# A change to a kernel

A Trainium2 kernel in Tile. Each change is traced through the code before it is run; then its result is given, and at the end why.

## The inputs

From the reference program:

~~~python
D_MODEL = 2048
BATCH = 1
SEQ = 256
DEPTH = 1
CHUNK = 64
Q_BLOCK = 128
EPS = 1e-6
ROPE_THETA = 10000.0
RET_HEADS = 8
RET_QK_DIM = 128
RET_V_DIM = 256
RET_QK_W = RET_HEADS * RET_QK_DIM
RET_V_W = RET_HEADS * RET_V_DIM
MLA_HEADS = 16
Q_LORA = 512
KV_LORA = 512
QK_NOPE = 128
QK_ROPE = 64
V_HEAD = 128
MLA_QK_DIM = QK_NOPE + QK_ROPE
MLA_V_W = MLA_HEADS * V_HEAD
D_FF = 4 * D_MODEL
IN_SPLITS = (RET_QK_W, RET_QK_W, RET_V_W, RET_V_W, Q_LORA, KV_LORA, QK_ROPE, D_MODEL, D_MODEL)
N_IN = sum(IN_SPLITS)
kernel_name = "hybrid_retention_mla_gated_encoder"
_drawn_inputs = setup_inputs
def setup_inputs(seed: int = 0) -> dict:
    key = jax.random.key(seed)
    ks = jax.random.split(key, 20)
    f32 = jnp.float32
    def nrm(k, shape, fan_in):
        return jax.random.normal(k, shape, f32) * (fan_in ** -0.5)
    def gain(k, shape):
        return 1.0 + 0.02 * jax.random.normal(k, shape, f32)
    x = jax.random.normal(ks[0], (BATCH, SEQ, D_MODEL), f32)
    start = jax.random.randint(ks[1], (BATCH, 1), 0, 4096, dtype=jnp.int32)
    positions = (start + jnp.arange(SEQ, dtype=jnp.int32)[None, :]).astype(jnp.int32)
    return {
        "x": x,
        "positions": positions,
        "norm_mix_g": gain(ks[2], (DEPTH, D_MODEL)),
        "w_in": nrm(ks[3], (DEPTH, D_MODEL, N_IN), D_MODEL),
        "ret_norm_g": gain(ks[4], (DEPTH, RET_V_W)),
        "w_ret_o": nrm(ks[5], (DEPTH, RET_V_W, D_MODEL), RET_V_W),
        "q_a_norm_g": gain(ks[6], (DEPTH, Q_LORA)),
        "w_q_b": nrm(ks[7], (DEPTH, Q_LORA, MLA_HEADS * MLA_QK_DIM), Q_LORA),
        "kv_a_norm_g": gain(ks[8], (DEPTH, KV_LORA)),
        "w_kv_b": nrm(ks[9], (DEPTH, KV_LORA, MLA_HEADS * (QK_NOPE + V_HEAD)), KV_LORA),
        "w_mla_o": nrm(ks[10], (DEPTH, MLA_V_W, D_MODEL), MLA_V_W),
        "w_out": nrm(ks[11], (DEPTH, D_MODEL, D_MODEL), D_MODEL),
        "norm_mlp_g": gain(ks[12], (DEPTH, D_MODEL)),
        "w_up": nrm(ks[13], (DEPTH, D_MODEL, D_FF), D_MODEL),
        "w_down": nrm(ks[14], (DEPTH, D_FF, D_MODEL), D_FF),
        "norm_f_g": gain(ks[15], (D_MODEL,)),
    }
def setup_inputs(seed=0):
    import zlib
    import numpy as np
    out = dict(_drawn_inputs(seed))
    spreads = {}
    factors = {'norm_mix_g': 3.887,
     'ret_norm_g': 22.912,
     'q_a_norm_g': 24.533,
     'kv_a_norm_g': 26.908,
     'norm_mlp_g': 12.366,
     'norm_f_g': 20.905}
    for name, (base, spread) in spreads.items():
        noise = np.random.default_rng([zlib.crc32(name.encode()), seed]).standard_normal(out[name].shape)
        drawn = base * np.exp(spread * noise) if base else spread * noise
        out[name] = __import__('jax').numpy.asarray(drawn.astype(out[name].dtype))
    for name, factor in factors.items():
        out[name] = (out[name] * factor).astype(out[name].dtype)
    return out
~~~

## The kernel

This version passes the check below. Parts that the changes do not touch are left out, as marked.

~~~python
import math
from contextlib import ExitStack
import numpy as np
import concourse.bass as bass
import concourse.bacc as bacc
import concourse.tile as tile
from concourse import mybir
from concourse._compat import with_exitstack
from concourse.bass_utils import run_bass_kernel_spmd
F32 = mybir.dt.float32
F32R = mybir.dt.float32r
BF16 = mybir.dt.bfloat16
# ... lines 13 to 15 left out
P = 128
S = 256
D = 2048
KT = D // P
LORA = 512
LT = LORA // P
RH = 8
MH = 16
CHUNK = 64
DFF = 8192
FT = DFF // P
SU = 3
SJ = KT // 2
ST = SU * 1024 // P
EARLY, LATE = 3, 2
AHEAD = 4
PAIRED = 6
MAKE = 7, 2 * EARLY + 18
SUMS = (4, 7, 10), (0, 1, 2)
MANUAL = {getattr(mybir.EngineType, n) for n in ('Activation', 'DVE', 'PE', 'SP', 'Pool')}
SSF = 68
DP = FT // 2
# ... lines 38 to 44 stand in the diff
EPS = 1e-6
QK_SCALE = float(192.0 ** -0.5)
LOWEST = -3.4e38
WARM = 8
MASKED = -3.0e38
MAGIC = 12582912.0
INV_2PI = float(np.float32(1.0 / (2.0 * math.pi)))
C1 = 6.25
C2 = 17.0 / 512.0
C3 = float(np.float32(2.0 * math.pi - C1 - C2))
PI_F = 3.1415925
V_MIX, V_RET, V_QA, V_KV, V_MLP, V_INV = 0, 16, 32, 36, 40, 56
N_VEC = 60
FIRSTS = 6
LEAD = S + FIRSTS * P
C_ID, C_MASK = 0, 128
# ... lines 61 to 91 left out
def block_kernel(ctx: ExitStack, tc: tile.TileContext, A):
    nc = tc.nc
    V, SC, G, PE = nc.vector, nc.scalar, nc.gpsimd, nc.tensor
    act = ctx.enter_context(tc.tile_pool(name="act", bufs=6))
    wp = ctx.enter_context(tc.tile_pool(name="wp", bufs=3))
    cp = ctx.enter_context(tc.tile_pool(name="cp", bufs=1))
    pmm = ctx.enter_context(tc.tile_pool(name="pmm", bufs=4, space=bass.MemoryType.PSUM))
    pat = ctx.enter_context(tc.tile_pool(name="pat", bufs=4, space=bass.MemoryType.PSUM))
    def big(name, dt=F32, shape=(P, KT, S)):
        return act.tile(list(shape), dt, tag="act16", name=name)
    class Pair:
        def __init__(self, name):
            self.t = [big(f"{name}{i}", F32R, (P, KT // 2, 2, S)) for i in range(2)]
        def both(self, k):
            return self.t[k // 8][:, k % 8].rearrange("p j n -> p (j n)")
        def hi(self, k, sl=slice(None)):
            return self.t[k // 8][:, k % 8, 0, sl]
        def lo(self, k, sl=slice(None)):
# ... lines 110 to 113 left out
    class Lora:
        def __init__(self, t):
            self.t = t
        def both(self, k):
            return self.t[:, k].rearrange("p j n -> p (j n)")
        def hi(self, k, sl=slice(None)):
            return self.t[:, k, 0, sl]
        def lo(self, k, sl=slice(None)):
            return self.t[:, k, 1, sl]
    def mmps(name):
        return pmm.tile([P, 512], F32, tag="mm", name=name)
    def atps(name):
        return pat.tile([P, 512], F32, tag="at", name=name)
    uid = [0]
    def wtile(kind, shape):
        uid[0] += 1
        dt, bufs = (F32, 5) if kind == "raw" else (F32R, 4)
        return wp.tile(shape, dt, tag=kind, bufs=bufs, name=f"{kind}{uid[0]}")
    def weights(src, shape, into=None):
        raw = wtile("raw", shape)
        hi, lo = into or (wtile(kind, shape) for kind in ("hi", "lo"))
        load = nc.sync.dma_start(raw, src)
        if uid[0] < 40:
            tc.keep_in_program_order(load)
        SC.copy(hi, raw)
        V.tensor_tensor(out=lo, in0=raw, in1=hi.bitcast(F32), op=ALU.subtract)
        return hi, lo
    HK = KT // 2
# ... lines 142 to 151 left out
    def t_unit(out, src, x):
        ws = [weights(src[:, half * HK : (half + 1) * HK], [P, HK, P]) for half in range(2)]
        for half, w in enumerate(ws):
            t_pass1(out, w, x, half * HK, HK, half == 0)
        for half, w in enumerate(ws):
            t_pass2(out, w, x, half * HK, HK, half == 1)
    def lora_pair(src, x, spare=False):
        hi, lo = weights(src, [P, 2, LT, P])
# ... lines 160 to 172 left out
    def n_tile(out, w, x, t, k0, nk, start, stop):
        ts = slice(t * P, (t + 1) * P)
        for k in range(nk):
            PE.matmul(out, x.hi(k0 + k, ts), w[0][:, k], start=start and k == 0, stop=False)
            PE.matmul(out, x.lo(k0 + k, ts), w[0][:, k], start=False, stop=False)
        for k in range(nk):
            PE.matmul(out, x.hi(k0 + k, ts), w[1][:, k], start=False, stop=stop and k == nk - 1)
    PRODUCTS = ((3, 0, 0), (4, 0, 1), (2, 1, 0), (5, 1, 1), (6, 2, 0), (1, 2, 1), (7, 3, 0))
    def combine(pair, j, o, pool=None):
# ... lines 182 to 188 left out
            x, q = wtile("raw", [P, n, 2, 2, P]), wtile("raw", [P, n, 4, P])
        hi, lo = pair.span(2 * j, 2 * n)
# ... lines 191 to 196 left out
        V.tensor_tensor(out=a2, in0=a11, in1=a12, op=ALU.subtract)
        V.tensor_tensor(out=a5, in0=a11, in1=a21, op=ALU.subtract)
        yield
        V.tensor_tensor(out=a6, in0=a2, in1=a21, op=ALU.subtract)
        V.tensor_tensor(out=a4, in0=a6, in1=a22, op=ALU.add)
        yield
        split(o[:, :, 0], o[:, :, 1], q)
    class Combos:
        FORM = {2: 0, 5: 1, 6: 2, 4: 3}
        RAW = {1: (1, 0), 3: (0, 1), 7: (1, 1)}
        def __init__(self, name, pair):
            self.name, self.pair, self.t = name, pair, []
# ... lines 209 to 221 left out
    def rings(pool, more, sraw, forms, big=None):
        slot[0] = -1
        env.update(pool=pool, more=more, sraw=sraw, forms=forms, big=big)
    def pair(shape):
        pool, more = env["pool"], env["more"]
        slot[0] += 1
        if slot[0] % (4 + more) < 4:
            return [wtile(kind, shape) for kind in ("hi", "lo")]
        if env["big"]:
            t = env["big"][:, slot[0] % (4 + more) - 4]
            n = math.prod(shape[1:])
            return [t[:, i, :n].rearrange("p (a b) -> p a b", a=shape[1]) for i in range(2)]
        return [
            pool.tile(shape, F32R, tag=f"more{kind}", bufs=more, name=f"more{kind}{uid[0]}_{slot[0]}")
            for kind in ("hi", "lo")
        ]
    class Step:
        def __init__(self, qs, src, x, j, between, end):
            self.qs, self.src, self.x, self.j, self.between, self.end = qs, src, x, j, between, end
            self.ws = {}
        def load(self, part):
            if part:
                return
            self.rb = wtile("raw", [P, 2, 512])
            if env["sraw"]:
                self.ra = env["pool"].tile([P, 2, 512], F32, tag="sraw", bufs=2, name=f"sraw{uid[0]}")
            else:
                self.ra = wtile("raw", [P, 2, 512])
            nc.sync.dma_start(self.ra, self.src[:, :2])
            nc.sync.dma_start(self.rb, self.src[:, 2:])
            forms = env["forms"]
            self.fa, self.fb = (forms[:, (2 * self.j + i) % forms.shape[1]] for i in range(2))
        def prep(self, part):
            if part == 0:
                V.tensor_tensor(
                    out=self.fa, in0=self.rb[:, 1:].to_broadcast([P, 2, 512]), in1=self.ra, op=ALU.add
                )
                self.middle()
            r = (self.ra, self.fa, self.fb, self.rb[:, :1])[part]
            hi, lo = pair([P, r.shape[1], 512])
            split(hi, lo, r)
            self.ws[part] = hi, lo
            if part == 0:
                V.tensor_tensor(out=self.fb[:, 0], in0=self.fa[:, 0], in1=self.ra[:, 1], op=ALU.add)
                V.tensor_tensor(out=self.fb[:, 1], in0=self.fb[:, 0], in1=self.rb[:, 0], op=ALU.add)
        def middle(self):
            pass
        def mm(self, part):
            if part == 0 and self.j == 0:
                self.qs.update({f: (mmps if f in (3, 4, 2, 5) else atps)(f"zs{uid[0]}{f}") for f in (3, 4, 2, 5, 6, 1, 7)})
            if part == 1:
                self.between()
            hi, lo = self.ws.pop(part)
            first, last = self.j == 0, self.j == SJ - 1
            for f, i, o in PRODUCTS:
                if i == part:
                    ah, al = self.x.get(f, self.j)
                    q = self.qs[f]
                    PE.matmul(q, ah, hi[:, o], start=first, stop=False)
                    PE.matmul(q, al, hi[:, o], start=False, stop=False)
                    PE.matmul(q, ah, lo[:, o], start=False, stop=last)
            if part == 3 and last:
# ... lines 284 to 298 stand in the diff
            self.left[f] -= 1
            q, (ah, al), (wh, wl) = self.q[f], a, w
            PE.matmul(q, ah, wh, start=start, stop=False)
            PE.matmul(q, ah, wl, start=False, stop=False)
            PE.matmul(q, al, wh, start=False, stop=self.left[f] == 0)
    class Tokens:
        def __init__(self, pair, j, sets):
            self.pair, self.j, self.sets = pair, j, sets
        def load(self):
            pass
        mix = prep = cut = load
        def block(self, k, t):
            ts = slice(t * P, (t + 1) * P)
            return self.pair.hi(2 * self.j + k, ts), self.pair.lo(2 * self.j + k, ts)
        def get(self, f):
            if f in Combos.RAW:
                return self.block(*Combos.RAW[f])
            c = self.sets[:, self.j]
            return c[:, 0, Combos.FORM[f]], c[:, 1, Combos.FORM[f]]
    class Eight:
        def __init__(self, banks, src, h, into=None):
            self.banks, self.src, self.h, self.into, self.raw, self.ws = banks, src, h, into, {}, {}
        def load(self, part):
            if part == 0:
                self.h.load()
            self.raw[part] = wtile("raw", [P, 2, 512])
            nc.sync.dma_start(self.raw[part], self.src[:, 1:3] if part else self.src[:, 0::3])
        def prep(self, part):
            if part == 0:
                self.h.prep()
            if self.into:
                if part == 0:
                    self.over = big(f"over{uid[0]}", F32R, (P, 2, 2, 2, 512))
                hi, lo = self.over[:, part, 0], self.over[:, part, 1]
            else:
                hi, lo = pair([P, 2, 512])
            split(hi, lo, self.raw.pop(part))
            self.ws[part] = hi, lo
        def add(self, part, t, c):
            hi, lo = self.ws[part]
            i = c if part else 1 - c
            self.banks.add(ROLE[t, c], self.h.block(part, t), (hi[:, i], lo[:, i]))
        def mm(self, part):
            for t in range(2):
                for c in range(2):
                    self.add(part, t, c)
            self.ws.pop(part)
            self.after(part)
        def after(self, part):
            pass
    class Seven(Step):
        def __init__(self, banks, src, h, n, end=None):
            super().__init__(None, src, None, n, None, end)
            self.banks, self.h = banks, h
        def load(self, part):
            if part == 0:
                self.h.load()
            super().load(part)
        def prep(self, part):
            if part == 0:
                self.h.mix()
                self.h.prep()
            super().prep(part)
        def middle(self):
            self.h.cut()
        def mm(self, part):
            hi, lo = self.ws.pop(part)
            for f, i, o in PRODUCTS:
                if i == part:
                    self.banks.add(f, self.h.get(f), (hi[:, o], lo[:, o]))
            if part == 3 and self.end:
                self.end()
    def partial(banks, tmp):
        q = banks.q
        def tt(o, a, b, op):
            V.tensor_tensor(out=o, in0=a, in1=b, op=op)
        t3, e, f, q5 = (tmp[:, i] for i in range(4))
        banks.rest = {(0, 0): q5, (0, 1): e, (1, 0): f, (1, 1): t3}
        SC.copy(t3, q[3])
        tt(e, q[6], t3, ALU.add)
        SC.copy(q5, q[5])
        tt(f, q[2], e, ALU.subtract)
        yield
        tt(e, e, q5, ALU.subtract)
        tt(q5, q5, f, ALU.add)
        yield
    later = []
    def soon(n):
        for entry in list(later):
            entry[0] -= 1
            if entry[0] < 0:
                later.remove(entry)
                entry[1]()
    def stream(parts, after):
        loaded = prepped = 0
        for n, (it, h) in enumerate(parts):
            ahead = AHEAD if n else 2
            while loaded < min(len(parts), n + ahead + 3):
                parts[loaded][0].load(parts[loaded][1])
                loaded += 1
            while prepped < min(len(parts), n + ahead + 1):
                parts[prepped][0].prep(parts[prepped][1])
                prepped += 1
# ... lines 402 to 411 stand in the diff
                later.extend([d if late else 2 * d + 1, lambda: next(sums)] for d in range(2))
            def last(part, banks=banks, half=half):
# ... lines 414 to 420 stand in the diff
                if m in at[half]:
                    j = s.pop(0)
                    st = Seven(banks, src[half, j], Tokens(x, j, sets), count, end if m == max(at[half]) else None)
                    parts += [(st, h) for h in range(4)]
                    count += 1
                else:
# ... lines 427 to 432 stand in the diff
        t3, e, f, q5 = (tmp[:, i] for i in range(4))
        c11, c12, c21, c22 = (out[:, t, c] for t in range(2) for c in range(2))
        def tt(eng, o, a, b, op=ALU.add):
            eng.tensor_tensor(out=o, in0=a, in1=b, op=op)
        SC.copy(t3, qs[3])
        tt(V, e, qs[6], t3)
        SC.copy(q5, qs[5])
        tt(V, f, qs[2], e, ALU.subtract)
        SC.copy(c12, qs[1])
        tt(V, c21, qs[4], f)
        SC.copy(c22, qs[7])
        tt(V, c11, q5, f)
        yield
        tt(V, e, e, q5, ALU.subtract)
        yield
        tt(V, c12, c12, e)
        yield
        tt(V, c22, c22, t3)
        yield
    def join(out, ps):
        t = rope_pool.tile([P, S], F32, tag="join", bufs=2, name="join")
        SC.copy(t, ps[:, S:])
        V.tensor_tensor(out=out, in0=ps[:, :S], in1=t, op=ALU.add)
    def joined(ps):
        t = rope_pool.tile([P, S], F32, tag="val", bufs=2, name="val")
        join(t, ps)
        return t
    def split(hi, lo, val, scale=None):
        if scale is None:
            SC.copy(hi, val)
            V.tensor_tensor(out=lo, in0=val, in1=hi.bitcast(F32), op=ALU.subtract)
        else:
            SC.activation(hi, val, AF.Copy, scale=scale)
            V.scalar_tensor_tensor(
                lo, in0=val, scalar=scale, in1=hi.bitcast(F32), op0=ALU.mult, op1=ALU.subtract
            )
# ... lines 469 to 477 left out
    rope_pool = rctx.enter_context(tc.tile_pool(name="rope", bufs=2))
# ... lines 479 to 481 left out
    for _ in range(WARM):
        PE.matmul(spin, cold[:, :P], cold, start=True, stop=True)
    xctx = ExitStack()
    xcp = xctx.enter_context(tc.tile_pool(name="xcp", bufs=1))
    xc = xcp.tile([P, 3, 2, 4, P], F32R, name="xc")
# ... lines 487 to 490 left out
        PE.matmul(out, sh, mh, start=start, stop=False)
        PE.matmul(out, sh, ml, start=False, stop=False)
        PE.matmul(out, sl, mh, start=False, stop=stop)
# ... lines 494 to 500 left out
    ident = con[:, C_ID : C_ID + P]
# ... lines 502 to 506 left out
        t = lead0[:, N_VEC:] if k == 0 else wtile("raw", [P, LEAD])
        d = N_VEC + k * LEAD
        cuts = {0: (-N_VEC, S, S + 3 * P, LEAD), 1: (0, S + 3 * P, LEAD)}.get(k, (0, LEAD))
        for c0, c1 in zip(cuts, cuts[1:]):
# ... lines 511 to 515 left out
        elif k in (7, 11):
# ... lines 517 to 520 left out
        hi, lo = (wtile(kind, [P, FIRSTS * P]) for kind in ("hi", "lo"))
# ... lines 522 to 529 left out
    vec = cp.tile([P, N_VEC], F32, name="vec")
# ... lines 531 to 537 left out
        for _ in range(2):
# ... lines 539 to 543 left out
        V.scalar_tensor_tensor(kk, in0=ang, scalar=-1.0, in1=ang, op0=ALU.mult, op1=ALU.max)
# ... lines 545 to 548 left out
    def rms(out, ss, n, width):
        V.tensor_scalar(out, ss, 1.0 / n, EPS, op0=ALU.mult, op1=ALU.add)
        G.tensor_tensor(out=out, in0=out, in1=negh[:, :width], op=ALU.pow)
# ... lines 552 to 554 left out
    rx = cp.tile([P, 2], F32, name="rx")
# ... lines 556 to 562 left out
    rxb = rope_pool.tile([P, S], F32, tag="rxb", bufs=1, name="rxb")
    V.tensor_copy(rxb, pb[:, :S])
    tabs = []
    def table(j):
# ... lines 567 to 572 left out
        tc.keep_in_program_order(SC.activation(sin, ang, AF.Sin, scale=sgn))
        tc.keep_in_program_order(SC.activation(cos, kk, AF.Sin, scale=-1.0, bias=halfpi))
# ... lines 575 to 577 left out
        tabs.append((cos, sin))
    table(0)
    table(1)
    def rope(out, ps, cos, sin, step):
        n = ps.shape[1]
        tmp = rope_pool.tile([P, n, S], F32, tag="rope", bufs=1, name="rope")
        cos, sin = (t.rearrange("p (o n) -> p o n", o=1) for t in (cos, sin))
        for d in range(0, P, step):
            s = d + step if (d // step) % 2 == 0 else d - step
            V.tensor_tensor(
                out=tmp[d : d + step],
                in0=ps[s : s + step],
                in1=sin[s : s + step].to_broadcast([step, n, S]),
                op=ALU.mult,
            )
        V.tensor_tensor(out=out, in0=ps, in1=cos.to_broadcast([P, n, S]), op=ALU.mult)
        V.tensor_tensor(out=out, in0=out, in1=tmp, op=ALU.add)
    qk = big("qk", shape=(P, 2, RH, S))
    class Turned:
        def __init__(self, u):
            self.u, self.raw, self.ws = u, {}, {}
        def load(self, part):
            self.raw[part] = wtile("raw", [P, HK, P])
            nc.sync.dma_start(self.raw[part], A["w_rqk"][self.u][:, part * HK : (part + 1) * HK])
        def prep(self, part):
            hi, lo = pair([P, HK, P])
            split(hi, lo, self.raw.pop(part))
            self.ws[part] = hi, lo
        def mm(self, part):
            if part == 0:
                self.ps = atps(f"qk{self.u}")
            w = self.ws.pop(part)
            t_pass1(self.ps, w, x, part * HK, HK, part == 0)
            t_pass2(self.ps, w, x, part * HK, HK, part == 1)
            if part:
                h, i = divmod(self.u, 2)
                if i == 0:
                    vals[h] = rope_pool.tile([P, 2, S], F32, tag="val", bufs=2, name=f"val{h}")
                join(vals[h][:, i], self.ps)
                if i:
                    later.append([1, lambda: rope(qk[:, :, h], vals.pop(h), *tabs[0], 64)])
    vals = {}
# ... lines 620 to 626 stand in the diff
    def run(parts, after=lambda n: None):
        with tc.manual_schedule(engines=MANUAL):
            stream(parts, after)
            while later:
                soon(0)
    def room(name, more, sraw, big=None):
        ctx = ExitStack()
        pool = ctx.enter_context(tc.tile_pool(name=name, bufs=1))
        tmp = pool.tile([P, 4, 512], F32, name=f"{name}sums")
        rings(pool, more, sraw, pool.tile([P, 2, 2, 512], F32, name=f"{name}forms"), big)
        return ctx, pool, tmp
    spare = big("sparea", F32R, (P, 2, 2, 1024))
    sums = big("sumsa", shape=(P, 8, 512))
    tmp = sums[:, :4]
    rings(None, 2, False, sums[:, 4:].rearrange("p (a b) n -> p a b n", a=2), spare)
    parts = [(t, h) for t in map(Turned, range(FIRSTS, 2 * RH)) for h in range(2)]
    making = iter([])
    def after(n):
        nonlocal making
        if n in XC:
            i = 2 * XC.index(n)
            making = combine(x, i, xc[:, i : min(i + 2, 3)], ip)
        next(making, None)
        if n in EARLIES:
            h = EARLIES.index(n)
            rope(qk[:, :, h], early[:, 2 * h : 2 * h + 2], *tabs[0], 64)
    run(product(parts, "rv", A["w_rv"], x, xc, tmp, SEVEN["rv"], tokens(rv, AF.Copy), range(KP)), after)
    ictx.close()
    ry = Pair("ry")
    def n_cols(name, src, x, c, between=()):
        pss = [mmps(f"{name}{c}{t}") for t in range(2)]
        todo = iter(between)
        for kq in range(4):
            n_unit(pss, src[4 * c + kq], x, 4 * kq, 4, kq == 0, kq == 3)
            fn = next(todo, None)
# ... lines 662 to 664 left out
    with tc.tile_pool(name="rp", bufs=1) as rp:
        dec = rp.tile([P, RH, 256], F32, name="dec")
        nc.sync.dma_start(dec, A["dec"])
        preps, sgs, sds, ons = {}, {}, {}, {}
        def ret_gates():
            for g in range(RH // 2):
                pss = [mmps(f"rg{g}{t}") for t in range(2)]
                for kq in range(4):
                    for kh in range(2):
                        src = A["w_rg"][4 * g + kq][:, 2 * kh : 2 * kh + 2]
# ... lines 675 to 690 left out
        def ret_scores(h):
            q, k = qk[:, 0, h], qk[:, 1, h]
            qs, ks, _ = preps[h]
# ... lines 694 to 702 left out
        def ret_values(h):
# ... lines 704 to 718 left out
            V.tensor_scalar(rs, mv[:, :, 1], EPS, None, op0=ALU.add)
            G.tensor_tensor(out=rs, in0=rs, in1=negh, op=ALU.pow)
            for t in range(2):
                V.tensor_scalar(
# ... lines 723 to 727 left out
                    op1=ALU.mult,
                )
            ons[h] = on
        def ret_out(h):
            on = ons.pop(h)
            sg = sgs[h // 2][:, :, h % 2 * S : h % 2 * S + S]
            V.tensor_tensor(out=on, in0=on, in1=sg, op=ALU.mult)
            pT = atps(f"rt{h}")
            for j in range(2):
                for t in range(2):
                    o = j * S + t * P
                    PE.transpose(pT[:, o : o + P], on[:, t, j * P : (j + 1) * P], ident)
            for j in range(2):
                e = 2 * h + j
                split(ry.hi(e), ry.lo(e), pT[:, j * S : (j + 1) * S], scale=vec[:, V_RET + e : V_RET + e + 1])
        ret_prep(0)
        gates = ret_gates()
        for h in range(RH):
            next(gates)
            next(gates)
            ret_scores(h)
            if h + 1 < RH:
                ret_prep(h + 1)
            if h > 1:
                ret_out(h - 2)
            next(gates)
            next(gates)
            ret_values(h)
        spare = big("spare", F32R, (P, 2, 2, 1024))
        m1 = big("m1", shape=(P, 2, D))
        ret_out(RH - 2)
# ... lines 759 to 769 stand in the diff
        if n == 20:
            making = combine(ry, 0, yc[:, :2], kp)
        elif n == 32 and yc.shape[1] > 2:
# ... lines 773 to 859 stand in the diff
        heads, probs, outs = {}, {}, {}
        vkp = big("vkp", F32R, (P, 8, 512))
        kcross = vkp[:, 4].rearrange("p (j n) -> p j n", j=2)
        kround = vkp[:, 7].rearrange("p (j n) -> p j n", j=2)
        kfull = mp.tile([P, 2, P], F32, name="kfull")
        G.memset(kfull, 0.0)
        sides = [slice(64 * j, 64 * j + 64) for j in range(2)]
        for j, b in enumerate(sides):
            V.tensor_copy(kfull[b, j], kpe[b, :P])
            SC.copy(kround[b, j], kpe[b])
            SC.copy(kcross[b, 1 - j], kpe[b])
        for j, b in enumerate(sides):
            other = sides[1 - j]
            for t in range(2):
                SC.copy(kround[other, j, t * P : (t + 1) * P], kfull[other, j])
            V.tensor_tensor(out=kcross[b, j], in0=kpe[b], in1=kround[b, j].bitcast(F32), op=ALU.subtract)
        def mla_scores(h):
# ... lines 877 to 879 left out
            pS = atps(f"ms{h}")
            PE.matmul(pS[:, :P], q0, k0, start=True, stop=False)
            PE.matmul(pS[:, :P], pe0[:, :P], kfull[:, j], start=False, stop=True)
            mm3(pS[:, P:384], (qs[:, 0], qs[:, 1]), (ks[:, 0], ks[:, 1]), stop=False)
            PE.matmul(pS[:, P:384], ps[:, j], kcross[:, j], start=False, stop=False)
            PE.matmul(pS[:, P:384], ps[:, j], kround[:, j], start=False, stop=True)
            pr = mp.tile([P, 384], F32, tag="pr", bufs=3, name=f"pr{h}")
            mx = mp.tile([P, 32], F32, tag="mx", bufs=4, name=f"mx{h}")[:, :4]
            parts = (slice(0, P), slice(P, 384))
            for j, sl in enumerate(parts):
                V.tensor_tensor_reduce(
                    pr[:, sl], pS[:, sl], mask[:, sl], QK_SCALE, LOWEST, ALU.add, ALU.max, mx[:, j : j + 1]
                )
            V.tensor_scalar(mx[:, :2], mx[:, :2], -1.0, None, op0=ALU.mult)
            for j, sl in enumerate(parts):
                SC.activation(
                    pr[:, sl], pr[:, sl], AF.Exp, bias=mx[:, j : j + 1],
                    accum_out=mx[:, 2 + j : 3 + j],
                )
            V.reciprocal(mx[:, 2:], mx[:, 2:])
            for j, sl in enumerate(parts):
                SC.activation(pr[:, sl], pr[:, sl], AF.Copy, scale=mx[:, 2 + j : 3 + j])
            probs[h] = pr
        def mla_turn(h):
            pr = probs[h]
            pT = atps(f"mt{h}")
# ... lines 906 to 925 left out
        cq, ckv = Lora(cc[:, :LT]), Lora(cc[:, LT:])
        mg = Pair("mg")
        mo = {}
        def mla_projections(g):
            j0 = 2 * (g % 2)
            raw = rope_pool.tile([P, 2, S], F32, tag="val", bufs=2, name=f"raw{g}")
# ... lines 932 to 976 left out
        def mo_part(c, kp):
            src = A["w_mla_o"][4 * c + kp // 2][:, kp % 2 * 2 : kp % 2 * 2 + 2]
# ... lines 979 to 1014 left out
        def merge_turn(c):
            for jj in range(2):
                pT = atps(f"mt{c}{jj}")
# ... lines 1018 to 1036 left out
    def mlp_turn(c):
        for jj in range(2):
            pT = atps(f"ht{c}{jj}")
# ... lines 1040 to 1075 left out
    def square(pair, ps):
        t = zp.tile([P, 2, S], F32, tag="hs", bufs=5, name=f"hs{pair}")
        SC.activation(t, ps.rearrange("p (j n) -> p j n", j=2), AF.Relu)
        store(pair, 0, t)
    class Unit:
        def __init__(self, i, order, between=None):
            self.i, self.order, self.between, self.raw, self.ws = i, order, between, {}, {}
        def load(self, part):
            self.raw[part] = wtile("raw", [P, HK, P])
            nc.sync.dma_start(self.raw[part], A["w_up"][self.i][:, part * HK : (part + 1) * HK])
        def prep(self, part):
            hi, lo = pair([P, HK, P])
            split(hi, lo, self.raw.pop(part))
            self.ws[part] = hi, lo
        def mm(self, part):
            if part == 0:
                self.ps = atps(f"z{self.i}")
            w = self.ws.pop(part)
            t_pass1(self.ps, w, hT, part * HK, HK, part == 0)
            t_pass2(self.ps, w, hT, part * HK, HK, part == 1)
            if part:
                self.evict()
            if self.between:
                self.between(part)
        def evict(self):
            pair, n = divmod(ST + self.i, 2)
# ... lines 1102 to 1104 left out
            def rest():
# ... lines 1106 to 1109 left out
    def turn(u, jj):
        pT = atps(f"zt{u}{jj}")
        for j in range(2):
            kt = 2 * jj + j
            for t in range(2):
                o = j * S + t * P
                src = zo[:, 0, 2 * t + kt // 4, kt % 4 * P : kt % 4 * P + P]
                PE.transpose(pT[:, o : o + P], src, ident)
        square(4 * u + jj, pT)
# ... lines 1119 to 1134 left out
    parts = [(e, h) for h in range(2) for e in early]
# ... lines 1136 to 1138 left out
    room = len(units) - len(whole)
# ... lines 1140 to 1157 left out
    hp = ctx.enter_context(tc.tile_pool(name="hp", bufs=1))
    combs, sets = {}, {}
    ssf = cp.tile([P, 2, SSF], F32, name="ssf")
    rf = cp.tile([P, 2], F32, name="rf")
    class Hidden:
        def __init__(self, j):
            self.j = j
        def load(self):
            self.raw = hp.tile([P, 2, S], F32, tag="hl", bufs=4, name=f"hl{uid[0]}")
            nc.sync.dma_start(self.raw, hid[self.j])
        def prep(self):
            self.t = hp.tile([P, 2, 2, S], F32R, tag="dd", bufs=4, name=f"dd{uid[0]}")
            split(self.t[:, 0], self.t[:, 1], self.raw)
# ... lines 1171 to 1184 left out
        def cut(self):
            if self.q is not None:
                split(sets[self.j][:, 0], sets[self.j][:, 1], self.q)
# ... lines 1188 to 1196 left out
    class Kept(Eight):
        def mm(self, part):
            pass
# ... lines 1200 to 1204 left out
        V.scalar_tensor_tensor(h, in0=p, scalar=rh2[:, t : t + 1], in1=h, op0=ALU.mult, op1=ALU.add)
    def finish(half, t, c, n, lo=0, hi=512):
        h = residual(half, t, c)[:, lo:hi]
        ps = both[half].q[ROLE[t, c]][:, lo:hi]
        V.scalar_tensor_tensor(h, in0=ps, scalar=rh2[:, t : t + 1], in1=h, op0=ALU.mult, op1=ALU.add)
        def square():
            SC.activation(ps, h, AF.Square, accum_out=ssf[:, t, n : n + 1])
        return square
    def scale(t, c):
        h = residual(0, t, c)
        V.tensor_tensor(out=h, in0=h, in1=gt[:, 0, c * 512 : (c + 1) * 512], op=ALU.mult)
# ... lines 1216 to 1226 left out
        V.scalar_tensor_tensor(r, in0=ssf[:, t, n : n + 1], scalar=1.0 / D, in1=r, op0=ALU.mult, op1=ALU.add)
# ... lines 1228 to 1237 left out
    both = [Banks("dn", half, DP, len(at)) for half, at in enumerate(DS)]
    order = [*range(ST // 2, DP), *range(ST // 2)]
    orders = order, placed(order, DS[0], DS[1])
    hooks, kept, count = {}, [], 0
    for half, banks in enumerate(both):
        at = DS[half]
        def end(banks=banks):
# ... lines 1245 to 1264 left out
    def after(n):
# ... lines 1266 to 1271 left out
        elif n in MAKE:
# ... lines 1273 to 1289 left out
    with tc.manual_schedule(engines=MANUAL):
        stream(parts, after)
        assert not later
        for t in range(2):
            for c in range(2):
# ... lines 1295 to 1304 left out
                else:
                    halves = [finish(1, t, 1, 3, 0, 256)]
                    halves.append(finish(1, t, 1, 4, 256, 512))
                    for square in halves:
                        square()
                    sums(t, 3)
                    sums(t, 4)
        for lo, hi in ((1024, 1280), (0, 256), (1280, 2048), (256, 1024)):
            normalize(1, lo, hi)
def _t_units(w):
    k, n = w.shape
    return np.ascontiguousarray(w.reshape(k // P, P, n // P, P).transpose(2, 1, 0, 3))
def _n_units(w):
    k, n = w.shape
    u = w.reshape(k // 512, 4, P, n // 512, 512).transpose(3, 0, 2, 1, 4)
    return np.ascontiguousarray(u.reshape(-1, P, 4, 512))
def _s_steps(w):
    k, n = w.shape
    b = w.reshape(k // 256, 2, P, n // 1024, 2, 512)
    q = np.stack([b[:, 0, :, :, 1], b[:, 1, :, :, 0], b[:, 1, :, :, 1], b[:, 0, :, :, 0]], axis=3)
    return np.ascontiguousarray(q.transpose(2, 0, 1, 3, 4))
def _cols(v):
    return np.asarray(v).reshape(-1, P).T
def kernel(x, positions, norm_mix_g, w_in, ret_norm_g, w_ret_o, q_a_norm_g, w_q_b,
           kv_a_norm_g, w_kv_b, w_mla_o, w_out, norm_mlp_g, w_up, w_down, norm_f_g):
    x2 = np.ascontiguousarray(np.asarray(x).reshape(S, D))
    w_in = np.asarray(w_in)[0]
    offs = np.cumsum([1024, 1024, 2048, 2048, 512, 512, 64, 2048])
    s_rq, s_rk, s_rv, s_rg, s_cq, s_ckv, s_kpe, s_gret, s_gmla = np.split(w_in, offs, axis=1)
    qb = np.asarray(w_q_b)[0].reshape(LORA, MH, 192)
    kvb = np.asarray(w_kv_b)[0].reshape(LORA, MH, 256)
    def four(w):
        u = _t_units(np.ascontiguousarray(w).reshape(LORA, -1))
        return np.ascontiguousarray(u.reshape(-1, 4, P, LT, P).transpose(0, 2, 1, 3, 4))
    rqk = np.stack([_t_units(s_rq), _t_units(s_rk)], axis=1).reshape(16, P, KT, P)
    xt = x2.reshape(S, KT, P).transpose(2, 1, 0)
    lead = np.concatenate([xt, *rqk[:FIRSTS]], axis=2)
    vecs = [_cols(v) for v in (norm_mix_g, ret_norm_g, q_a_norm_g, kv_a_norm_g, norm_mlp_g)] + [_rope_cols()]
    ins = {
        "x": x2,
        "lead": np.ascontiguousarray(np.concatenate(vecs + [lead.reshape(P, -1)], axis=1)),
        "positions": np.ascontiguousarray(np.asarray(positions).reshape(S)),
        "con": _consts(),
        "dec": _decay(),
        "w_rqk": rqk,
        "w_rv": _s_steps(s_rv),
# ... lines 1351 to 1360 stand in the diff
        "w_kn": four(kvb[:, :, :128]),
        "w_v": _n_units(np.ascontiguousarray(kvb[:, :, 128:]).reshape(LORA, D)),
        "w_mla_o": _n_units(np.asarray(w_mla_o)[0]),
        "w_out": _n_units(np.asarray(w_out)[0]),
        "w_up_s": _s_steps(np.asarray(w_up)[0][:, : SU * 1024]),
        "w_up": _t_units(np.asarray(w_up)[0][:, SU * 1024 :]),
        "w_down": _s_steps(np.asarray(w_down)[0]),
        "norm_f_g": np.ascontiguousarray(np.asarray(norm_f_g).reshape(D)),
    }
    nc = bacc.Bacc("TRN2", target_bir_lowering=False, num_devices=1, dynamic_dma_scratch_size=2048)
    A = {
        n: nc.dram_tensor(n, a.shape, mybir.dt.from_np(a.dtype), kind="ExternalInput").ap()
        for n, a in ins.items()
    }
    A["out"] = nc.dram_tensor("out", (S, D), F32, kind="ExternalOutput").ap()
    with tile.TileContext(nc, schedule_with_timeline_sim=True) as tc:
        block_kernel(tc, A)
    res = run_bass_kernel_spmd(nc, [ins], core_ids=[0])
    return np.asarray(res.results[0]["out"]).reshape(1, S, D)
~~~

## The check

Each version is built for the chip and then run in the instruction-level simulator with its race detector on. The run must end, and the outputs must be finite and agree with the reference within bounds. A version can fail by a data race, a semaphore race, a deadlock, NaN or inf, wrong values, a read of memory that it has not written, or a refusal by the build. The simulator fills memory that was never written with NaN and refuses most reads of bytes that still belong to an earlier tile. Tile gives a tile its slot at its first write; tiles of one tag take their slots in the order in which the code first writes them, while other ready work may be reordered; a deadlock over slots is found when the kernel is built.

## Change 1, to the kernel above

~~~diff
--- before.py
+++ after.py
@@ -38,7 +38,7 @@
 KP = KT // 2
 XC = 2, 10
 EARLIES = 7, 15, 60
-SEVEN = {"rv": ((2, 4, 5), (2, 4, 5)), "gr": ((3, 5), (2, 4, 5)), "yr": ((2, 4, 5), (2, 4, 5)), "gm": ((3, 5, 6), (2, 4, 5))}
+SEVEN = {"rv": ((2, 4, 5), (2, 4, 5)), "gr": ((3, 5), (2, 4, 5)), "yr": ((2, 4, 5), (2, 4, 5)), "c": ((3, 5, 6),), "gm": ((4, 5, 6), (2, 4, 5))}
 DS = (4, 7, 9, 12, 14, 17, 19, 22, 24, 27), (3, 5, 7, 9, 11, 13, 15, 17, 19, 21, 24, 27)
 KEPT = 3
 MORE = 3
@@ -284,15 +284,16 @@
                 self.end()
     ROLE = {(0, 0): 0, (0, 1): 1, (1, 0): 4, (1, 1): 7}
     class Banks:
-        def __init__(self, name, half, pairs, steps):
+        def __init__(self, name, half, pairs, steps, parity=None):
             self.name, self.half, self.q = name, half, {}
+            self.parity = half if parity is None else parity
             self.left = {f: steps for f in range(1, 8)}
             self.left[0] = 0
             for f in ROLE.values():
                 self.left[f] += 2 * (pairs - steps)
         def add(self, f, a, w):
             if f not in self.q:
-                self.q[f] = (mmps if (f in ROLE.values()) == (self.half == 0) else atps)(f"{self.name}{self.half}{f}")
+                self.q[f] = (mmps if (f in ROLE.values()) == (self.parity == 0) else atps)(f"{self.name}{self.half}{f}")
                 start = True
             else:
                 start = False
@@ -402,10 +403,10 @@
             it.mm(h)
             after(n)
             soon(n)
-    def product(parts, name, src, x, sets, tmp, at, done, order):
+    def product(parts, name, src, x, sets, tmp, at, done, order, flip=0, extra=None, slow=2):
         count = sum(isinstance(p, Seven) for p, h in parts if h == 0)
-        for half in range(2):
-            banks = Banks(name, half, KP, len(at[half]))
+        for half in range(len(at)):
+            banks = Banks(name, half, KP, len(at[half]), (half + flip) % 2)
             def end(banks=banks, half=half):
                 sums = partial(banks, tmp)
                 late = max(at[half]) > KP - 3
@@ -414,7 +415,7 @@
                 if part:
                     for t in range(2):
                         for c in range(2):
-                            later.append([2 * t + c, lambda t=t, c=c: done(banks, t, c, 2 * half + c)])
+                            later.append([slow * t + (slow > 1) * c, lambda t=t, c=c: done(banks, t, c, 2 * half + c)])
             s = list(range(sets.shape[1]))[: len(at[half])]
             n = [j for j in order if j not in s]
             for m in range(KP):
@@ -427,6 +428,8 @@
                     j = n.pop(0)
                     st = Eight(banks, src[half, j], Tokens(x, j, sets))
                     parts += [(st, h) for h in range(2)]
+                if extra and m == 1:
+                    parts.append((extra, 0))
             st.after = last
         return parts
     def s_end(qs, out, tmp):
@@ -620,7 +623,7 @@
     rv = big("rv", shape=(P, 2, D))
     def tokens(out, act):
         def done(banks, t, c, col):
-            o = out[:, t, col * 512 : (col + 1) * 512]
+            o = (out() if callable(out) else out)[:, t, col * 512 : (col + 1) * 512]
             V.tensor_tensor(out=o, in0=banks.q[ROLE[t, c]], in1=banks.rest[t, c], op=ALU.add)
             later.append([1, lambda: SC.activation(o, o, act, scale=rx[:, t : t + 1])])
         return done
@@ -759,11 +762,77 @@
         ret_out(RH - 1)
     kctx, kp, tmp = room("kb", 2, False, spare)
     yc = kp.tile([P, max(map(len, SEVEN["yr"])), 2, 4, P], F32R, name="yc")
+    kpe = rope_pool.tile([P, S], F32, tag="kpe", bufs=1, name="kpe")
+    craw = kp.tile([P, 2, 2, LORA], F32, name="craw")
+    ssc = kp.tile([P, 2, 2], F32, name="ssc")
+    rc = kp.tile([P, 2, 2], F32, name="rc")
+    lazy = {}
+    def late(name, *args, **kw):
+        if name not in lazy:
+            lazy[name] = big(name, *args, **kw)
+        return lazy[name]
     def gated(banks, t, c, col):
         o, p = m1[:, t, col * 512 : (col + 1) * 512], banks.rest[t, c]
         V.tensor_tensor(out=p, in0=banks.q[ROLE[t, c]], in1=p, op=ALU.add)
         V.tensor_tensor(out=o, in0=o, in1=p, op=ALU.mult)
+    def compressed(banks, t, c, col):
+        o, p = craw[:, t, c], banks.rest[t, c]
+        V.tensor_tensor(out=o, in0=banks.q[ROLE[t, c]], in1=p, op=ALU.add)
+        def square():
+            SC.activation(p, o, AF.Square, scale=rx[:, t : t + 1], accum_out=ssc[:, c, t : t + 1])
+        later.append([1, square])
+    class Key:
+        def load(self, part):
+            self.raw = wtile("raw", [P, KT, 64])
+            nc.sync.dma_start(self.raw, A["w_kpe"])
+        def prep(self, part):
+            self.ws = [t.rearrange("p k (j n) -> p k j n", j=2) for t in pair([P, HK, P])]
+            for i, t in enumerate(self.ws):
+                split(t[:, :, 0], t[:, :, 1], self.raw[:, i * HK : (i + 1) * HK])
+        def mm(self, part):
+            ps = atps("kpe")
+            for k in range(KT):
+                w = self.ws[k // HK][:, k % HK].rearrange("p j n -> p (j n)")
+                PE.matmul(ps, w, x.both(k), start=k == 0, stop=k == KT - 1)
+            a, b = (rope_pool.tile([P, S], F32, tag="join", bufs=2, name=f"key{i}") for i in range(2))
+            lo, hi = slice(0, 64), slice(64, P)
+            SC.copy(a[lo], ps[lo, S:])
+            SC.copy(b[lo], ps[hi, :S])
+            V.tensor_tensor(out=a[lo], in0=ps[lo, :S], in1=a[lo], op=ALU.add)
+            V.tensor_tensor(out=a[lo], in0=a[lo], in1=b[lo], op=ALU.add)
+            V.tensor_tensor(out=a[lo], in0=a[lo], in1=rxb[lo], op=ALU.mult)
+            SC.copy(a[hi], a[lo])
+            def turn():
+                rope(*(t.rearrange("p (o n) -> p o n", o=1) for t in (kpe, a)), *tabs[1], 32)
+            later.append([2, turn])
+    def norm(c):
+        rms(rc[:, c], ssc[:, c], LORA, 2)
+        V.tensor_tensor(out=rc[:, c], in0=rc[:, c], in1=rx, op=ALU.mult)
+        for t in range(2):
+            V.tensor_scalar(craw[:, t, c], craw[:, t, c], rc[:, c, t : t + 1], None, op0=ALU.mult)
+    def turned(c):
+        cc = late("cc", F32R, shape=(P, 2 * LT, 2, S))
+        s = 1 - c
+        pTs = [mmps(f"lt{s}{jj}") for jj in range(2)]
+        for jj, pT in enumerate(pTs):
+            for j in range(2):
+                for t in range(2):
+                    o = j * S + t * P
+                    k = 2 * jj + j
+                    PE.transpose(pT[:, o : o + P], craw[:, t, c, k * P : (k + 1) * P], ident)
+        def cut():
+            for jj, pT in enumerate(pTs):
+                for j in range(2):
+                    k = 2 * jj + j
+                    g = (V_QA, V_KV)[s] + k
+                    o = cc[:, LT * s + k]
+                    split(o[:, 0], o[:, 1], pT[:, j * S : (j + 1) * S], scale=vec[:, g : g + 1])
+        later.append([1, cut])
     parts = product([], "gr", A["w_gret"], x, xc, tmp, SEVEN["gr"], tokens(m1, AF.Sigmoid), range(KP))
+    product(parts, "yr", A["w_ret_o"], ry, yc, tmp, SEVEN["yr"], gated, range(KP))
+    product(parts, "c", A["w_c"], x, xc, tmp, SEVEN["c"], compressed, range(KP), 0, Key(), 1)
+    begin = len(parts)
+    product(parts, "gm", A["w_gmla"], x, xc, tmp, SEVEN["gm"], tokens(lambda: late("gm", shape=(P, 2, D)), AF.Sigmoid), range(KP), 1)
     making = iter([])
     def after(n):
         nonlocal making
@@ -773,87 +842,14 @@
             making = combine(ry, 2, yc[:, 2:], kp)
         if n % 2 == 0:
             next(making, None)
-    run(product(parts, "yr", A["w_ret_o"], ry, yc, tmp, SEVEN["yr"], gated, range(KP)), after)
+        if n - begin in (3, 4):
+            norm(n - begin - 3)
+        if n - begin in (5, 6):
+            turned(n - begin - 5)
+    run(parts, after)
     kctx.close()
+    cc, gm = lazy["cc"], lazy["gm"]
     with ExitStack() as mctx:
-        cc = big("cc", F32R, shape=(P, 2 * LT, 2, S))
-        kpe = rope_pool.tile([P, S], F32, tag="kpe", bufs=1, name="kpe")
-        lp = ExitStack()
-        lpool = lp.enter_context(tc.tile_pool(name="lp", bufs=1))
-        def lora_norm(s, parts):
-            n = len(parts) // 2
-            cn = lpool.tile([P, 2, LORA], F32, name=f"cn{s}")
-            ss = lpool.tile([P, 2, 32], F32, name=f"ss{s}")[:, :, :n]
-            for i, (t, c0, ps) in enumerate(parts):
-                o = cn[:, t, c0 : c0 + ps.shape[1]]
-                SC.activation(
-                    o, ps, AF.Square, scale=rx[:, t : t + 1], accum_out=ss[:, t, i // 2 : i // 2 + 1]
-                )
-            r = lpool.tile([P, 64], F32, name=f"rc{s}")[:, :2]
-            if n == 1:
-                rms(r, ss[:, :, 0], LORA, 2)
-            else:
-                V.tensor_tensor(out=r, in0=ss[:, :, 0], in1=ss[:, :, 1], op=ALU.add)
-                rms(r, r, LORA, 2)
-            V.tensor_tensor(out=r, in0=r, in1=rx, op=ALU.mult)
-            for t, c0, ps in parts:
-                V.tensor_scalar(cn[:, t, c0 : c0 + ps.shape[1]], ps, r[:, t : t + 1], None, op0=ALU.mult)
-            return cn
-        def lora_turn(s, cn):
-            pTs = [atps(f"lt{s}{jj}") for jj in range(2)]
-            for jj, pT in enumerate(pTs):
-                for j in range(2):
-                    for t in range(2):
-                        o = j * S + t * P
-                        k = 2 * jj + j
-                        PE.transpose(pT[:, o : o + P], cn[:, t, k * P : (k + 1) * P], ident)
-            yield
-            for jj, pT in enumerate(pTs):
-                for j in range(2):
-                    k = 2 * jj + j
-                    g = (V_QA, V_KV)[s] + k
-                    o = cc[:, LT * s + k]
-                    split(o[:, 0], o[:, 1], pT[:, j * S : (j + 1) * S], scale=vec[:, g : g + 1])
-            yield
-        pkv = [[mmps(f"kv{t}"), mmps(f"kw{t}")] for t in range(2)]
-        for k in range(0, KT, 2):
-            for half in range(2):
-                w = weights(A["w_ckv"][k // 2, half], [P, 2, 288])
-                for t in range(2):
-                    n_tile(pkv[t][half][:, :288], w, x, t, k, 2, k == 0, k == KT - 2)
-        kn = lpool.tile([P, 2, 2, 64], F32, name="kn")
-        for t in range(2):
-            for j in range(2):
-                SC.activation(kn[:, t, j], pkv[t][1][:, 224:288], AF.Copy, scale=rx[:, t : t + 1])
-        cn = lora_norm(1, [(t, 288 * j, pkv[t][j][:, : 288 - 64 * j]) for j in range(2) for t in range(2)])
-        def late_turn():
-            for _ in lora_turn(1, cn):
-                pass
-            pk = atps("pk")
-            for t in range(2):
-                PE.transpose(pk[:, t * P : (t + 1) * P], kn[:, t].rearrange("p j n -> p (j n)"), ident)
-            rope(
-                kpe.rearrange("p (o n) -> p o n", o=1), pk[:, :S].rearrange("p (o n) -> p o n", o=1), *tabs[1], 32
-            )
-        pcq = [atps(f"cq{t}") for t in range(2)]
-        for k in range(0, KT, 2):
-            w = weights(A["w_cq"][k // 2], [P, 2, 512])
-            for t in range(2):
-                n_tile(pcq[t], w, x, t, k, 2, k == 0, k == KT - 2)
-            if k == 2:
-                late_turn()
-        gm = big("gm", shape=(P, 2, D))
-        kctx, kp, tmp = room("kc", 2, False)
-        turning = None
-        def after(n):
-            nonlocal turning
-            if n == 0:
-                turning = lora_turn(0, lora_norm(0, [(t, 0, pcq[t]) for t in range(2)]))
-            elif n in (2, 3):
-                next(turning)
-        run(product([], "gm", A["w_gmla"], x, xc, tmp, SEVEN["gm"], tokens(gm, AF.Sigmoid), range(KP)), after)
-        kctx.close()
-        lp.close()
         xctx.close()
         mp = mctx.enter_context(tc.tile_pool(name="mp", bufs=1))
         my = Pair("my")
@@ -1351,10 +1347,8 @@
         "w_rg": _n_units(s_rg),
         "w_gret": _s_steps(s_gret),
         "w_ret_o": _s_steps(np.asarray(w_ret_o)[0]),
-        "w_cq": np.ascontiguousarray(s_cq.reshape(8, 2, P, 512).transpose(0, 2, 1, 3)),
-        "w_ckv": np.ascontiguousarray(
-            np.concatenate([s_ckv, s_kpe], axis=1).reshape(8, 2, P, 2, 288).transpose(0, 3, 2, 1, 4)
-        ),
+        "w_c": _s_steps(np.concatenate([s_ckv, s_cq], axis=1)),
+        "w_kpe": np.ascontiguousarray(s_kpe.reshape(KT, P, 64).transpose(1, 0, 2)),
         "w_gmla": _s_steps(s_gmla),
         "w_qpe": four(qb[:, :, 128:]),
         "w_qn": four(qb[:, :, :128]),
~~~

### Trace

1. Hunks in order.
- `SEVEN` gains `"c": ((3, 5, 6),)`, and gm's first half moves from (3, 5, 6) to (4, 5, 6).
- `Banks` takes a `parity` that chooses between the `mm` and `at` PSUM tags.
- `product` gains `flip`, `extra` and `slow`, and loops over `len(at)` halves.
- `tokens` accepts a callable output.
- `kpe` moves up; `craw`, `ssc` and `rc` are new in the `kb` pool; `late`, `compressed`, `Key`, `norm` and `turned` are new.
- gr, yr, c and gm run in one stream, with hooks relative to `begin`.
- The old lora code, the `lp` and `kc` pools and `late_turn` go.
- Host arrays `w_cq` and `w_ckv` become `w_c` and `w_kpe`.

2. Part numbers. An Eight has 2 parts, a Seven 4. gr: 20 + 22 = 42. yr: 44, so c starts at 86. c: m0 86-87, m1 88-89, Key 90, m2 91-92, m3 93-96, m4 97-98, m5 99-102, m6 103-106, m7 107-108. `begin` = 109. gm: m0 109-110 to m3 115-116, Sevens 117-128, m7 129-130, then half 1 from 131. The `n == 20` and `n == 32` combines keep their positions, as gr and yr were already one list.

3. Bank parity. Parities run gr 0,1; yr 0,1; c 0; gm 1,0, so they alternate throughout. With parity 0, roles 0,1,4,7 take the four `mm` slots and 2,3,5,6 the four `at` slots. At 86, c takes `mm` slots whose yr tiles `partial` has read. At 109, gm takes `at` slots whose c tiles were read by `partial` in soon(106) and soon(107). Every reader is emitted earlier.

4. Does Key's `atps("kpe")` at 90 find a slot? yr's last role tiles sit in `at`; `gated` reads them at soon(85), (86), (87) and (88). The slot is free before 90. c's Sevens need four `at` tiles from 93, and the copies and first add that read `ps` are emitted at 90.

5. Do the transposes collide with gm? c's role tiles are in `mm`. With `slow` = 1, `later.append([slow * t + (slow > 1) * c` gives 0,0,1,1, so `done` runs at soon(108) and soon(109). `turned(0)` at 114 takes two `mm` tiles and `turned(1)` at 115 two more; their cuts run at soon(115) and soon(116). gm's first Seven asks for `mm` at 117. With the former position m = 3 it would have begun at 115; the move to (4, 5, 6) puts it after both cuts.

6. Is `ssc` complete before `norm`? The t=0 `done` appends `[1, square]` during soon(108), whose list copy excludes it; it runs at soon(110). The t=1 squares run at soon(111). `norm(0)` is emitted at 112 and `norm(1)` at 113. Both scale `craw` before the transposes at 114 and 115. The square's scratch `p` is a piece of `tmp`, next rewritten by gm's `partial` at 128. c's own partial yields run at 106 and 107, before the sums at 108.

7. Column roles. `w_c` is ckv then cq, 1024 wide, so `_s_steps` gives [1, 8, P, 4, 512] and `src[0, j]` exists. c=0 is ckv: `s = 1 - c` = 1, gain `V_KV`, rows `LT * 1 + k`. c=1 writes rows 0 to 3 with `V_QA`. This matches `Lora(cc[:, :LT])` as cq. The squared sum uses rx, and `rc * rx` scales the raw sum, as before.

8. Key's arithmetic. `w_kpe` is [P, 16, 64], 4096 bytes, the raw slot size. Each of the two pair tiles, viewed [P, 8, 2, 64], holds hi and lo for eight k. `w` is [128, 128]; `x.both(k)` is [128, 512]; output is one full bank. Rows 0-63 hold hi times x hi and x lo; rows 64-127, columns up to S, hold lo times x hi. `a` sums these three. `SC.copy(b[lo], ps[hi, :S])` makes the partition move, so the Vector add has both SBUF inputs starting at partition 0, the same-quadrant condition the Trainium skill asks for on VectorE. The first add has one PSUM input only.

9. Is all of `a` written before the rope? `SC.copy(a[hi], a[lo])` fills the upper half after the rxb multiply. The rope runs at soon(92); its two SBUF inputs start at the same `s`. Old kn carried rx before `tabs[1]`, and `rxb` now plays that part. The lines forming `pb` are left out; the name and shape fit rx over tokens. Both `join` slots are used, with no later `join` taker before the rope in this stream.

10. The six `act16` slots. Live in yr: x 2, ry 2, spare, m1. ry dies at yr's end. `cc` is first written at soon(115), `gm` after 130, so they take ry's slots. spare stays the pair ring through gm, so six are held, never seven. Later pairs find x and spare freed, the same number of free slots as before.

11. Rings and order. Preps reach part n + 4 and the pair ring has six slots, so V waits only for matmuls up to n - 2, already emitted. Key takes one raw and one pair slot, like an Eight part. V, Pool, ACT and PE edges in `norm` and `turned` all point back in emission order. `Key()` is not a Seven, so `count` is unaffected.

12. Space. Old `lp` was 4096·2 + 256·4 + 1024 = 10240; old `kc` was 8192 + 8192 + 16384 = 32768; together 43008 bytes. New `kb` is 8192 + 8192 + 12288 + 8192 = 36864 plus two tiny tiles, below that, with `xcp` and `rope_pool` open in both cases. What `combine` adds to `kp` is left out; two 4096-byte scratch tiles, as in its raw branch, would bring `kb` to 45056, about 2 KiB above the old peak. The overall total cannot be formed from the printed lines.

13. Names. `late` inside `end` is local. The `late` helper, `begin`, `lazy`, `kpe` and `xc` exist before `run`. `cc, gm = lazy["cc"], lazy["gm"]` comes after the drained run.

14. Weighing. No ordering, value or slot fault was found. Riskiest is `turned`'s borrowing of `mm` banks, closed by gm's (4, 5, 6) and cuts at 115 and 116. What remains open is an unseen space total and the unseen `pb` lines. The forecast is a pass.

Verdict before the run: it passes the check (chance of passing: 80 in 100).

### Result

The version passed the check. It also gave the right result on a Trainium2 chip.

## Why change 1 passed

A near version read memory that it had not written, or went out of bounds:

~~~text
RuntimeError: Attempt to read data for sbuf tensor ssc_2735 (id: 447) accessed memory that's potentially conflicting with
  - on7_2691 (line 715, id: 435)
~~~

From that version to this one:

~~~diff
--- before.py
+++ after.py
@@ -404,5 +404,5 @@
             after(n)
             soon(n)
-    def product(parts, name, src, x, sets, tmp, at, done, order, flip=0, extra=None):
+    def product(parts, name, src, x, sets, tmp, at, done, order, flip=0, extra=None, slow=2):
         count = sum(isinstance(p, Seven) for p, h in parts if h == 0)
         for half in range(len(at)):
@@ -416,5 +416,5 @@
                     for t in range(2):
                         for c in range(2):
-                            later.append([2 * t + c, lambda t=t, c=c: done(banks, t, c, 2 * half + c)])
+                            later.append([slow * t + (slow > 1) * c, lambda t=t, c=c: done(banks, t, c, 2 * half + c)])
             s = list(range(sets.shape[1]))[: len(at[half])]
             n = [j for j in order if j not in s]
@@ -831,5 +831,5 @@
     parts = product([], "gr", A["w_gret"], x, xc, tmp, SEVEN["gr"], tokens(m1, AF.Sigmoid), range(KP))
     product(parts, "yr", A["w_ret_o"], ry, yc, tmp, SEVEN["yr"], gated, range(KP))
-    product(parts, "c", A["w_c"], x, xc, tmp, SEVEN["c"], compressed, range(KP), 0, Key())
+    product(parts, "c", A["w_c"], x, xc, tmp, SEVEN["c"], compressed, range(KP), 0, Key(), 1)
     begin = len(parts)
     product(parts, "gm", A["w_gmla"], x, xc, tmp, SEVEN["gm"], tokens(lambda: late("gm", shape=(P, 2, D)), AF.Sigmoid), range(KP), 1)
~~~

The place most easily broken is the gap between the delayed squares and `norm`. `it.mm(h)`, `after(n)`, `soon(n)` run in that order. So a delay of d appended during `mm(n)` fires at `soon(n + d)`. A `[1, square]` appended inside `soon(k)` misses that pass and fires at `soon(k + 2)`. All this is code.

The c product ends at part 108 and `begin` is 109, so `norm(0)` and `norm(1)` are emitted in `after(112)` and `after(113)`.

Here `slow` is 1, and `slow * t + (slow > 1) * c` gives 0, 0, 1, 1. `compressed` runs at 108 and 109, and the squares at 110 and 111. All of `ssc` is written before `rms` reads it.

The near version used `2 * t + c`. Its t=1 sums ran at 110 and 111 and their squares at `soon(112)` and `soon(113)`, each just after the `norm` that reads them. The deciding rule is the check's: it refuses most reads of bytes that still belong to an earlier tile. Its message names `ssc` as the tile read and `on7` as the earlier owner. That the columns are `ssc[:, 0, 1]` and `ssc[:, 1, 1]` is likely; the message does not print them. Tile can order a read only after writes already emitted.

The trace in hindsight. The forecast was right. Step 6 decided it: squares at 110 and 111, `norm` at 112 and 113, with the delays taken from step 5. Step 14 ranked `turned`'s banks as riskiest, though the near run failed at `ssc`.

Step 3 is false where it says the c tiles are read "in soon(106) and soon(107)". `partial` reads `q[3]`, `q[6]`, `q[5]` and `q[2]` before its first `yield`, so every such PSUM read is emitted at soon(106); soon(107) touches only `tmp`. Its conclusion stands.

Step 12 rested on left-out `combine` lines, and step 9 on the unseen forming of `pb`. The pass shows that space suffices; the right result, in simulator and on chip, settles `rxb` for these inputs.

To carry over. When separate hooks and a delayed queue replace straight-line code, compute the emission index of every delayed write, including entries appended while the queue is being drained, and compare it with the index of the hook that reads it.
